# A change to a kernel

A Trainium2 kernel in raw Bass. Each change is traced through the code before it is run; then its result is given, and at the end why.

## The inputs

From the reference program:

~~~python
D_MODEL = 2048
BATCH = 1
SEQ = 256
DEPTH = 1
CHUNK = 64
Q_BLOCK = 128
FOX_HEADS = 8
FOX_HEAD_DIM = 128
DIFF_HEADS = 8
DIFF_QK_DIM = 64
DIFF_HEAD_DIM = 2 * DIFF_QK_DIM
ROPE_DIM = DIFF_QK_DIM // 4
ROPE_THETA = 500000.0
D_FF = 5504
CONV_WIDTH = 3
EPS = 1e-6
NEG_INF = -1e30
FOX_W = FOX_HEADS * FOX_HEAD_DIM
DIFF_W = DIFF_HEADS * DIFF_HEAD_DIM
MIX_W = FOX_W + DIFF_W
IN_COLS = 3 * FOX_W + FOX_HEADS + 3 * DIFF_W
kernel_name = "hybrid_fox_diffattn_convffn"
_drawn_inputs = setup_inputs
def setup_inputs(seed: int = 0) -> dict:
    key = jax.random.key(seed)
    ks = jax.random.split(key, 20)
    f32 = jnp.float32
    nrm = lambda k, shape, s: jax.random.normal(k, shape, f32) * s
    gain = lambda k, shape: 1.0 + 0.02 * jax.random.normal(k, shape, f32)
    return {
        "x": jax.random.normal(ks[0], (BATCH, SEQ, D_MODEL), f32),
        "norm1_g": gain(ks[1], (DEPTH, D_MODEL)),
        "w_in": nrm(ks[2], (DEPTH, D_MODEL, IN_COLS), D_MODEL ** -0.5),
        "b_forget": 3.0 + 0.5 * jax.random.normal(ks[3], (DEPTH, FOX_HEADS), f32),
        "fox_q_g": gain(ks[4], (DEPTH, FOX_HEAD_DIM)),
        "fox_k_g": gain(ks[5], (DEPTH, FOX_HEAD_DIM)),
        "diff_q_g": gain(ks[6], (DEPTH, DIFF_QK_DIM)),
        "diff_k_g": gain(ks[7], (DEPTH, DIFF_QK_DIM)),
        "lam_q1": nrm(ks[8], (DEPTH, DIFF_QK_DIM), 0.1),
        "lam_k1": nrm(ks[9], (DEPTH, DIFF_QK_DIM), 0.1),
        "lam_q2": nrm(ks[10], (DEPTH, DIFF_QK_DIM), 0.1),
        "lam_k2": nrm(ks[11], (DEPTH, DIFF_QK_DIM), 0.1),
        "diff_subln_g": gain(ks[12], (DEPTH, DIFF_HEAD_DIM)),
        "w_out": nrm(ks[13], (DEPTH, MIX_W, D_MODEL), MIX_W ** -0.5),
        "norm2_g": gain(ks[14], (DEPTH, D_MODEL)),
        "w_up": nrm(ks[15], (DEPTH, D_MODEL, 2 * D_FF), D_MODEL ** -0.5),
        "conv_w": nrm(ks[16], (DEPTH, CONV_WIDTH, 2 * D_FF), CONV_WIDTH ** -0.5),
        "conv_b": nrm(ks[17], (DEPTH, 2 * D_FF), 0.02),
        "w_down": nrm(ks[18], (DEPTH, D_FF, D_MODEL), D_FF ** -0.5),
    }
def setup_inputs(seed=0):
    import zlib
    import numpy as np
    out = dict(_drawn_inputs(seed))
    spreads = {}
    factors = {'norm1_g': 2.754,
     'fox_q_g': 8.0,
     'fox_k_g': 8.0,
     'diff_q_g': 4.749,
     'diff_k_g': 5.14,
     'lam_k1': 8.0,
     'lam_q2': 8.0,
     'diff_subln_g': 5.8,
     'norm2_g': 4.179,
     'conv_b': 4.385}
    for name, (base, spread) in spreads.items():
        noise = np.random.default_rng([zlib.crc32(name.encode()), seed]).standard_normal(out[name].shape)
        drawn = base * np.exp(spread * noise) if base else spread * noise
        out[name] = __import__('jax').numpy.asarray(drawn.astype(out[name].dtype))
    for name, factor in factors.items():
        out[name] = (out[name] * factor).astype(out[name].dtype)
    return out
~~~

## The kernel

This version passes the check below. Parts that the changes do not touch are left out, as marked.

~~~python
from contextlib import ExitStack
import numpy as np
import concourse.bass as bass
from concourse import mybir
F32 = mybir.dt.float32
F32R = mybir.dt.float32r
ALU = mybir.AluOpType
ACT = mybir.ActivationFunctionType
AX_X = mybir.AxisListType.X
P = 128
S, D, F = 256, 2048, 5504
H = 8
HD = 128
HEADS = 2 * H
M = S // P
KT = D // P
FT = F // P
QKV = 3 * HD
CHUNK, ROPE_HALF, DQK = 64, 8, 64
# ... lines 20 to 22 left out
RING = 4
PW = 1024
W0 = 2 * (QKV + H)
W1 = 2 * QKV
WARM_UP = 11
XW = 2 * S
IN_PIECES = 8 * HEADS
BATCH = 4
FULL = FT // BATCH
LAST = FT - FULL * BATCH
OUT_PIECES, UP_PIECES, DOWN_PIECES = KT * KT // 8, (FULL + 1) * KT, FT * KT // 8
OUT0 = IN_PIECES
UP0 = OUT0 + OUT_PIECES
UP_LAST0 = UP0 + FULL * KT
DOWN0 = UP0 + UP_PIECES
UW, LW = BATCH * P, LAST * P
UB = S + 2
# ... lines 40 to 43 left out
SROW = P + S
# ... lines 45 to 47 left out
R_DG, R_BF, R_LAM, R_FG, R_END = np.cumsum([0, 8 * 2 * ROPE_HALF // 2, M * H, 4 * DQK, 2 * HD]).tolist()
V_G1, V_G2, V_SG, V_DQ, V_DK, V_CW, V_END = np.cumsum([0, KT, KT, 1, 1, 1, 8 * FT]).tolist()
B_T, B_S, B_O = 4, 5, 7
UP_BANKS = [[2, 3, 6, 7], [0, 1, 4, 5]]
OUT_BANKS = [0, 1, 6, 3] + [4, 5, 0, 1] * 3
PAIR = [(h, b) for b in range(3) for h in (0, 1)] + [(0, 3)] + [(h, c - h) for c in range(4, 8) for h in (0, 1)] + [(1, 7)]
# ... lines 54 to 69 stand in the diff
        def sem(name):
            return ctx.enter_context(nc.semaphore(name))
        ps = ctx.enter_context(nc.psum_tensor("ps", [P, 8 * 512], F32))
        raw = sb("raw", RING * PW)
        w_hi = sb("w_hi", RING * PW, F32R)
# ... lines 75 to 87 left out
        with ExitStack() as att:
            def sa(name, cols, dt=F32, parts=P):
                return sb(name, cols, dt, parts, att)
# ... lines 91 to 95 left out
            row = sa("row", R_END)
            ones_row = sa("ones_row", S, F32, H)
            warm_r = sa("warm_r", 512, F32R)
            qkv = sa("qkv", 3 * M * QKV)
            sq = sa("sq", M * 2 * HD)
            qn = sa("qn", 2 * M * 2 * HD)
            ss, ss2, rs, rsg, nt8 = [sa(n, 8) for n in ("ss", "ss2", "rs", "rsg", "nt8")]
# ... lines 103 to 113 left out
            rl = sa("rl", 4)
# ... lines 115 to 119 left out
            cT = sa("cT", S, F32, H)
            cq = sa("cq", M * H)
            sg = sa("sg", 1)
            with ExitStack() as early:
                xtok = sb("xtok", M * D, stack=early)
# ... lines 125 to 130 stand in the diff
            qkT = sa("qkT", 512)
            qnT = sa("qnT", 512)
# ... lines 133 to 140 left out
        raw_landed = [sem(f"raw_landed{s}") for s in range(RING)]
# ... lines 142 to 155 left out
        hi_ready, split_done, piece_used = sem("hi_ready"), sem("split_done"), sem("piece_used")
        evac_done, z_evac = sem("evac_done"), sem("z_evac")
# ... lines 158 to 164 stand in the diff
        pt_done, pT_ready, pv_done = sem("pt_done"), sem("pT_ready"), sem("pv_done")
        osq_done, oturn_done, ors_done, onorm_done = sem("osq_done"), sem("oturn_done"), sem("ors_done"), sem("onorm_done")
        mixhi_done, mixlo_done = sem("mixhi_done"), sem("mixlo_done")
# ... lines 168 to 179 left out
        def bank(b, lo=0, n=512):
            return ps[:, b * 512 + lo:b * 512 + lo + n]
        def f32(ap):
# ... lines 183 to 188 stand in the diff
            return slot(raw, g % RING, w)
        def first_landed(g):
            return ahead_landed[g - RING] if RING <= g < RING + AHEAD else raw_landed[g % RING]
# ... lines 192 to 209 left out
        def x1_block(o, m, blk, at=0, n=BLOCK):
# ... lines 211 to 214 left out
        def _(sp):
# ... lines 216 to 221 left out
            for g, (h, b) in enumerate(PAIR):
# ... lines 223 to 226 left out
                if g and h == 0:
                    sp.dma_start(first_raw(g, W0), w0_d[b]).then_inc(first_landed(g), 16)
                if h == 1:
                    sp.dma_start(first_raw(g, W1), win_d[b * P:(b + 1) * P, :]).then_inc(first_landed(g), 16)
            for c in range(4):
                m, k = divmod(c, 2)
                sp.dma_start(xtok[:, c * PW:(c + 1) * PW], xtok_d[m][:, k * PW:(k + 1) * PW]).then_inc(xtok_landed[c], 16)
            sp.dma_start(row[:, 0:R_FG], row_d[0:1, 0:R_FG].partition_broadcast(P)).then_inc(row_landed, 16)
            def in_pieces(i):
                for b in range(RING):
                    sp.wait_ge(split_done, i * RING + (b - RING + 1))
                    sp.dma_start(slot(raw, b, W1), win_d[bass.ds(i * (RING * P) + (b - 8) * P, P), :]
                                 ).then_inc(raw_landed[b], 16)
            sp.dma_start(const[:, 0:C_EARLY], const_d[:, 0:C_EARLY]).then_inc(const_landed, 16)
            with sp.Fori(4, 15) as i:
                in_pieces(i)
            sp.wait_ge(c_ready, 1)
            sp.dma_start(c_d, cT[:]).then_inc(c_stored, 16)
            sp.dma_start(row[:, R_FG:R_END], row_d[0:1, R_FG:R_END].partition_broadcast(P)).then_inc(fox_landed, 16)
            sp.dma_start(const[:, C_FM:C_FM + P], const_d[:, C_EARLY:C_EARLY + P]).then_inc(fox_landed, 16)
            in_pieces(15)
            in_pieces(16)
            sp.wait_ge(c_stored, 16)
# ... lines 250 to 257 stand in the diff
                    for b in range(RING):
# ... lines 259 to 265 stand in the diff
                sp.wait_ge(split_done, g - RING + 1)
                sp.dma_start(slot(raw, g % RING), wrest_d[(g - IN_PIECES) * P:(g - IN_PIECES + 1) * P, :]
                             ).then_inc(raw_landed[g % RING], 16)
            def store(count, o, m, blk, at=0, n=BLOCK):
                sp.wait_ge(o_done, count)
                c = o * PW + blk * BLOCK + at
                sp.dma_start(out_d[m * P:(m + 1) * P, c:c + n], x1_block(o, m, blk, at, n)).then_inc(stored, 16)
# ... lines 273 to 278 left out
            sp.wait_ge(stored, 16 * 9)
        @block.tensor
        def _(pe):
# ... lines 282 to 295 left out
            def transposes(f, p, kind):
                pe.wait_ge(normed if kind == "fox" else rope_done, f)
                for i in range(2 * M):
                    qk, m = i // M, i % M
                    c = (p * M + m) * 2 * HD + qk * HD
# ... lines 301 to 307 stand in the diff
                        w = (qb + 1) * P
# ... lines 309 to 314 stand in the diff
                for i in range(3):
# ... lines 316 to 322 stand in the diff
                if kind == "fox":
                    pe.matmul(bank(B_O, 0, S), v[0], pT[:, 0:S], start=True, stop=False, skip_group_check=True)
                    pe.matmul(bank(B_O, P, P), v[1], pT[:, S:SROW], start=False, stop=True,
                              skip_group_check=True).then_inc(pv_done, 1)
                    return
                pe.matmul(bank(B_O, 0, P), pT[:, 0:P], v[0], start=True, stop=True, skip_group_check=True)
                pe.matmul(bank(B_O, P, P), pT[:, P:S], v[0], start=False, stop=False, skip_group_check=True)
                pe.matmul(bank(B_O, P, P), pT[:, S:SROW], v[1], start=False, stop=True,
                          skip_group_check=True).then_inc(pv_done, 1)
# ... lines 332 to 342 left out
            def attention_steps(f, p, kind, b, at):
# ... lines 344 to 350 stand in the diff
                    values(f, p, kind)
            def projection(f, par, b):
                pe.wait_ge(split_done, f * 8 + (b + 1))
                if b == 0:
                    pe.wait_ge(evac_done, f * 4 - 4)
                for k2 in range(2):
                    last = mm3_tokens(par, QKV, 2 * b + k2, b % RING, k2)
                last.then_inc(piece_used, 1)
            def frame(f, par, kind, at=None, trail=False, late=False, forget=False, spill=False):
                for b in range(8):
# ... lines 361 to 368 stand in the diff
                        pe.wait_ge(c_ready, 1)
                    attention_steps(f, 1 - par, kind, b, at)
                    if forget and b == FORGET_AT["turn"]:
                        forget_turn()
# ... lines 373 to 376 left out
            for g, (h, b) in enumerate(PAIR):
                for k2 in range(2):
                    if g < HALVED and k2 == 0:
                        pe.wait_ge(lo_first, g + 1)
                    else:
                        pe.wait_ge(split_done, g + 1)
# ... lines 383 to 401 left out
            for b in range(8):
# ... lines 403 to 405 left out
                if b == 3:
                    out_transposes(1)
                    pe.wait_ge(pT_ready, 2)
                    transposes(3, 0, "diff")
                if b == 4:
                    values(2, 1, "diff")
                    scores(3, "diff")
                if b == 6:
                    out_transposes(2)
                if b == 7:
# ... lines 416 to 423 stand in the diff
            frame(HEADS - 1, 1, "fox", BLOCK_AT, spill=True)
            for b in range(8):
                pe.wait_ge(split_done, OUT0 + b + 1)
                for t in (0, 1, 2, 4, 5, 6, 3, 7) if b == 0 else range(8):
                    kt, n = 2 * b + t // 4, t % 4
                    if b == 0 and t == 0:
                        pe.wait_ge(evac_done, 4 * (HEADS - 1))
                    if b == 0 and t == 3:
                        pe.wait_ge(evac_done, 4 * HEADS)
                    if kt >= KT - 2 and n == 0:
                        pe.wait_ge(mixlo_done, kt + 1)
                    mxt = mixed[:, kt * 2 * S:(kt + 1) * 2 * S]
# ... lines 436 to 441 stand in the diff
                if n >= 6:
                    pe.wait_ge(x1_done, n - 5 if n < 8 else n - 3)
                for b in range(2):
                    g = 8 + 2 * (n - 4) + b
                    pe.wait_ge(split_done, OUT0 + g + 1)
# ... lines 447 to 451 left out
            def up_piece(nb, k, banks, w):
                pe.wait_ge(split_done, nb * KT + (UP0 + k + 1))
# ... lines 454 to 523 left out
        def _(act):
# ... lines 525 to 538 left out
            def evacuate(used, par, slot_, scale=True):
# ... lines 540 to 544 left out
                for m in range(M):
                    act.activation(qkv[:, (slot_ * M + m) * QKV:(slot_ * M + m + 1) * QKV], bank(2 * par + m, 0, QKV),
                                   ACT.Copy, scale=scales[m]).then_inc(evac_done, 1)
            def guess_rsqrt(y, x, x_ready, ln_done, guess, count):
                act.wait_ge(x_ready, count)
                act.activation(y, x, ACT.Ln).then_inc(ln_done, 1)
# ... lines 551 to 571 stand in the diff
                    for qb in range(2):
                        lo, n = c * SROW + qb * P, P * (1 + qb)
                        i = 2 * c + qb
                        last = act.activation(s_sb[:, lo:lo + n], s_sb[:, lo:lo + n], ACT.Exp, bias=nmx[:, i:i + 1],
# ... lines 576 to 582 stand in the diff
                    act.activation(pT[:, S:SROW], bank(B_T, S, P), ACT.Copy, scale=r1[:, 1:2]).then_inc(pT_ready, 1)
                    return
                act.activation(pT[:], bank(B_T, 0, SROW), ACT.Copy).then_inc(pT_ready, 1)
            def mix_hi(f, kind):
                act.wait_ge(pv_done if kind == "fox" else oturn_done, f)
                if kind == "fox":
                    src, scale = bank(B_O, 0, S), 1.0
                else:
                    src, scale = bank(B_O, S, S), sg[:]
                act.activation(part(tile(mixed, f - 1, 2 * S, 2 * S), 0), by_half(src), ACT.Copy,
                               scale=scale).then_inc(mixhi_done, 1)
            def out_sums(f):
                act.wait_ge(pv_done, f)
# ... lines 596 to 601 left out
            def attention_steps(f, kind, b, at):
                if b == at.get("turn"):
                    copy_qkT(f, kind)
                if b == at["scores"]:
                    exps(f, kind)
                if b == at.get("probs"):
                    copy_pT(f)
                if b == at.get("values") and kind == "fox":
                    mix_hi(f, kind)
# ... lines 611 to 628 left out
            def head_norm(f, kind):
                n = 4 if kind == "fox" else 8
# ... lines 631 to 656 stand in the diff
                        forget_steps(b)
            def first_pair(g):
                h, b = PAIR[g]
                if g < HALVED:
                    half = (W1 if h else W0) // 2
                    for k in range(2):
# ... lines 663 to 666 left out
                        else:
                            act.wait_ge(raw_landed[g], 16)
                        act.activation(slot(w_hi, g, half, k * half), slot(raw, g, half, k * half),
                                       ACT.Copy).then_inc(hi_ready if k else hi_first, 1)
# ... lines 671 to 700 left out
                    exps(2, "diff")
# ... lines 702 to 712 left out
                    exps(1, "diff")
# ... lines 714 to 718 left out
            for b in range(8):
# ... lines 720 to 732 left out
                if b == 4:
                    out_sums(2)
                    out_guess(2)
                    exps(3, "diff")
                if b == 5:
                    mix_hi(2, "diff")
# ... lines 739 to 750 stand in the diff
                act.wait_ge(x1_done, n + 1)
                act.activation(part(tile(xs, n, 2 * S, 2 * S), 0), by_half(tile(xT, n)), ACT.Copy,
                               scale=tile(vec, n, 1, 1, V_G2)).then_inc(x1hi_done, 1)
                act.activation(sqt[:, par * S:(par + 1) * S], tile(xT, n), ACT.Square).then_inc(x1sq_done, 1)
# ... lines 755 to 760 stand in the diff
                split_hi(OUT0 + g, g % RING, OUT0 // RING + 1 + g // RING)
# ... lines 762 to 783 left out
            def move_up(pb, c, par, w):
                i, jj = divmod(c, 4)
# ... lines 786 to 791 left out
                src = utT[32 * i:32 * (i + 1), 0:2 * n * P].rearrange("p (m n j t) -> p m n j t", m=M, n=n, j=4)[:, :, :, jj]
                dst = uT[32 * jj:32 * (jj + 1), par * 2 * BATCH * UB:(par * 2 * BATCH + n) * UB].rearrange("p (n q) -> p n q", q=UB)
                dst = dst[:, :, 2:UB].rearrange("p n (m t) -> p m n t", m=M)[:, :, :, 32 * i:32 * (i + 1)]
# ... lines 795 to 880 left out
            def move_block(i, jj):
                src = x1_t[32 * i:32 * (i + 1), :].rearrange("p (n m t) -> p m n t", n=KT, m=M)[:, :, :, 32 * jj:32 * (jj + 1)]
                dst = x1_tok[32 * jj:32 * (jj + 1), :].rearrange("p (m n d) -> p m n d", n=KT, m=M)[:, :, :, 32 * i:32 * (i + 1)]
# ... lines 884 to 891 left out
        def _(dve):
# ... lines 893 to 902 left out
            def newton(out, x, y, t, guess, count, sq_done, half_done, done):
                dve.wait_ge(guess, count)
                dve.tensor_tensor(t, y, y, ALU.mult).then_inc(sq_done, 1)
                dve.wait_ge(sq_done, count)
                dve.scalar_tensor_tensor(out=t, in0=x, scalar=-0.5, in1=t, op0=ALU.mult, op1=ALU.mult).then_inc(half_done, 1)
                dve.wait_ge(half_done, count)
                dve.scalar_tensor_tensor(out=out, in0=t, scalar=1.5, in1=y, op0=ALU.add, op1=ALU.mult).then_inc(done, 1)
# ... lines 910 to 914 left out
            def norm_stats(f, kind, unscaled=False):
# ... lines 916 to 920 left out
                if unscaled:
# ... lines 922 to 924 left out
                                                 eps_q[:, m:m + 1], None, ALU.add)
# ... lines 926 to 932 stand in the diff
                newton(rs[:, 0:n], ss2[:, 0:n], rsg[:, 0:n], nt8[:, 0:n], rstd_guess, f, rstd_sq, rstd_half, rstd_done)
                dve.wait_ge(rstd_done, f)
                dve.wait_ge(evac_done, f * 4)
                if kind == "diff":
                    for m in range(M):
                        src = qkv[:, (v * M + m) * QKV:(v * M + m) * QKV + 2 * HD].rearrange("p (n w) -> p n w", w=w)
                        by = rs[:, m * 4:(m + 1) * 4].unsqueeze(2).to_broadcast([P, 4, w])
                        to = qn[:, (p * M + m) * 2 * HD:(p * M + m + 1) * 2 * HD].rearrange("p (n w) -> p n w", w=w)
                        last = dve.tensor_tensor(to, src, by, ALU.mult)
                    last.then_inc(normed, 1)
                    return
                if isinstance(f, int) and f == H + 1:
                    dve.wait_ge(fox_ready, 1)
# ... lines 946 to 960 stand in the diff
                    dve.wait_ge(head_bias, f)
                dve.wait_ge(s_done, f)
                n = 2 if kind == "fox" else 4
                for i in range(n):
                    c, lo, w = i // 2, (i % 2) * P, P * (1 + i % 2)
                    add = hbias[:, lo:lo + w] if kind == "fox" else const[:, C_DM + lo:C_DM + lo + w]
                    last = dve.tensor_tensor_reduce(out=s_sb[:, c * SROW + lo:c * SROW + lo + w], in0=bank(B_S + c, lo, w),
                                                    in1=add, scale=1.0, scalar=NEG, op0=ALU.add, op1=ALU.max,
                                                    accum_out=mx[:, i:i + 1])
# ... lines 970 to 983 stand in the diff
                dve.scalar_tensor_tensor(out=tile(le, f % 2, M, M), in0=lsum[:, 0:2], scalar=EPS, in1=lsum[:, 0:2], op0=ALU.mult,
                                         op1=ALU.mult)
                dve.wait_ge(recip_done, f)
                if first:
                    dve.wait_ge(lam_ready, 1)
                dve.scalar_tensor_tensor(out=rll[:], in0=lsum[:, 0:2], scalar=lams[:, 1:2], in1=rl[:, 2:4], op0=ALU.mult,
                                         op1=ALU.mult).then_inc(lrecip_done, 1)
                dve.wait_ge(lrecip_done, f)
                for qb in range(2):
                    lo, w = qb * P, P * (1 + qb)
                    last = dve.scalar_tensor_tensor(out=pd[:, lo:lo + w], in0=s_sb[:, SROW + lo:SROW + lo + w],
# ... lines 995 to 1000 stand in the diff
                                         op1=ALU.add).then_inc(ors_in, 1)
# ... lines 1002 to 1007 left out
            def mix_lo(f, kind):
                dve.wait_ge(mixhi_done, f)
                mxt = tile(mixed, f - 1, 2 * S, 2 * S)
                if kind == "fox":
                    dve.tensor_tensor(part(mxt, 1), by_half(bank(B_O, 0, S)), part(f32(mxt), 0),
                                      ALU.subtract).then_inc(mixlo_done, 1)
                else:
                    dve.scalar_tensor_tensor(out=part(mxt, 1), in0=by_half(bank(B_O, S, S)), scalar=sg[:],
                                             in1=part(f32(mxt), 0), op0=ALU.mult, op1=ALU.subtract).then_inc(mixlo_done, 1)
            def forget_bias(f):
                first = isinstance(f, int) and f == H + 1
# ... lines 1019 to 1021 left out
                for qb in range(2):
                    lo, w = qb * P, P * (1 + qb)
                    last = dve.scalar_tensor_tensor(out=hbias[:, lo:lo + w], in0=tile(cbc, f - (H + 1), w),
                                                    scalar=tile(cq, f - (H + 1), 1, M, qb),
                                                    in1=const[:, C_FM + lo:C_FM + lo + w], op0=ALU.subtract,
                                                    op1=ALU.add)
# ... lines 1028 to 1038 stand in the diff
                if kind == "fox" and b == 0:
                    forget_bias(f)
                if trail and b == TRAIL_AT["sums"]:
# ... lines 1042 to 1046 left out
            def parameters():
# ... lines 1048 to 1050 left out
                dve.scalar_tensor_tensor(out=qsc[:], in0=vec[:, V_DQ:V_DQ + 1], scalar=float(DQK) ** 0.5,
                                         in1=vec[:, V_DK:V_DK + 1], op0=ALU.mult, op1=ALU.mult).then_inc(gains_ready, 1)
# ... lines 1053 to 1072 left out
            def forget_logits():
                dve.wait_ge(z_evac, M)
                dve.tensor_tensor(z_part(1), z_part(0), row[:, R_BF:R_BF + M * H], ALU.add).then_inc(z_step, 1)
                dve.wait_ge(z_step, 1)
                dve.tensor_scalar(z_part(3), z_part(1), -1.0, None, ALU.mult).then_inc(z_step, 1)
# ... lines 1078 to 1087 left out
            def split_next(f, b, w=W1):
                split_lo(f * 8 + (b + 4), b % RING, w)
            def forget_steps(b):
                if b == FORGET_AT["logits"]:
# ... lines 1092 to 1109 stand in the diff
                        forget_steps(b)
            def first_pair(g):
# ... lines 1112 to 1114 left out
                if g < HALVED:
                    half = (W1 if h else W0) // 2
                    for k in range(2):
# ... lines 1118 to 1120 left out
                        dve.tensor_tensor(slot(w_lo, g, half, k * half), slot(raw, g, half, k * half),
                                          f32(slot(w_hi, g, half, k * half)),
                                          ALU.subtract).then_inc(split_done if k else lo_first, 1)
# ... lines 1124 to 1167 left out
            for b in range(8):
                if b == 4:
                    out_stats(2)
                    dve.wait_ge(p_ready, 2)
                    row_maxima(3, "diff")
                    norm_o(2)
                if b == 5:
                    dve.wait_ge(pt_done, 2)
# ... lines 1176 to 1184 left out
                    norm_o(1)
                split_next(3, b)
# ... lines 1187 to 1198 stand in the diff
                dve.tensor_tensor(u, by_parity(bank(b, S, S)), by_half(tile(xT, n)), ALU.add).then_inc(xu_done, 1)
                dve.wait_ge(xu_done, n + 1)
                dve.tensor_tensor(by_half(tile(xT, n)), by_parity(bank(b, 0, S)), u, ALU.add).then_inc(x1_done, 1)
            def x1_lo(n):
                dve.wait_ge(x1hi_done, n + 1)
                xst = tile(xs, n, 2 * S, 2 * S)
                dve.scalar_tensor_tensor(out=part(xst, 1), in0=by_half(tile(xT, n)), scalar=tile(vec, n, 1, 1, V_G2),
                                         in1=part(f32(xst), 0), op0=ALU.mult,
                                         op1=ALU.subtract).then_inc(h2_ready, 1)
# ... lines 1208 to 1214 stand in the diff
            def out_split(g):
                split_lo(OUT0 + g, g % RING)
            def out_tile(n):
                if n >= 4:
                    dve.wait_ge(piece_used, OUT0 + 2 * n + 2)
# ... lines 1220 to 1401 left out
def lay_out(x, norm1_g, w_in, b_forget, fox_q_g, fox_k_g, diff_q_g, diff_k_g, lam_q1, lam_k1, lam_q2, lam_k2,
# ... lines 1403 to 1437 left out
    turn = 2 * ROPE_HALF
    row = np.concatenate([dq[:turn], dq[:turn], dk[:turn], dk[:turn], b_forget[0], b_forget[0],
                          lam_q1[0], lam_k1[0], lam_q2[0], lam_k2[0], fox_q_g[0], fox_k_g[0]])[None]
    def turned(g, fill):
# ... lines 1442 to 1447 left out
    return dict(xT=f(xT), xtok=f(np.asarray(x)[0].reshape(M, P, D)), w0=f(head(0)), win=f(win), wrest=f(np.concatenate([out0, out1, up, down])), const=f(const),
                row=f(row), vec=f(vec))
# ... lines 1450 to 1459 left out
~~~

## The check

Each version is built for the chip and then run in the instruction-level simulator with its race detector on. The run must end, and the outputs must be finite and agree with the reference within bounds. A version can fail by a data race, a semaphore race, a deadlock, NaN or inf, wrong values, a read of memory that it has not written, or a refusal by the build. The simulator fills memory that was never written with NaN and refuses most reads of bytes that still belong to an earlier tile.

## Change 1, to the kernel above

~~~diff
--- before.py
+++ after.py
@@ -54,16 +54,17 @@
 X_BEFORE = (2, 4, 6, 7, 9, 11, 13)
 HALVED, AHEAD = 4, 8
 PAIR_END0 = PAIR.index((0, 7)) + 1
-BLOCK_AT = dict(scores=5, probs=7)
-MOVES = {1: (0, 4), 2: (4, 9), 3: (9, 14), 4: (14, 16)}
-FOX1_AT = dict(turn=2, scores=3, probs=6, values=7)
+BLOCK_AT = dict(scores=6)
+QK0, P_STOP = H + 1, HEADS - 1
 DIFF_AT = dict(turn=2, scores=3, probs=6, values=7)
 TRAIL_AT = dict(sums=1, norm=2, turn=4, hi=5, lo=6)
 CONV_TAIL = {11 + 3 * t: (FULL - 1, t, BATCH) for t in range(BATCH)} | {28 + 3 * t: (FULL, t, LAST) for t in range(LAST)}
 FORGET_AT = dict(scale=0, logits=0, exp=1, log=2, turn=3)
-OUT_AT = dict(turn=1, scores=2, probs=4, values=5)
+OUT_AT = dict(turn=0, scores=2, probs=4, values=5)
 def hybrid_layer_kernel(nc, xT_d, xtok_d, w0_d, win_d, wrest_d, const_d, row_d, vec_d, out_d):
     c_d = nc.dram_tensor("c_scratch", (H, S), F32, kind="Internal").ap()
+    qk_d = nc.dram_tensor("qk_scratch", (P, 2 * S), F32, kind="Internal").ap()
+    p_d = nc.dram_tensor("p_scratch", (P, SROW), F32, kind="Internal").ap()
     with ExitStack() as ctx:
         def sb(name, cols, dt=F32, parts=P, stack=ctx):
             return stack.enter_context(nc.sbuf_tensor(name, [parts, cols], dt))
@@ -125,6 +126,7 @@
             cbc = sa("cbc", H * S)
             s_sb = sa("s_sb", 2 * SROW)
             pd = sa("pd", SROW)
+            pdT = sa("pdT", SROW)
             pT = sa("pT", SROW)
             osq = sa("osq", S)
             on = sa("on", S)
@@ -158,7 +160,8 @@
         sumsq_done, rstd_half, rstd_done, normed = sem("sumsq_done"), sem("rstd_half"), sem("rstd_done"), sem("normed")
         gains_ready, gained = sem("gains_ready"), sem("gained")
         rope_prod, rope_done, trig_ready = sem("rope_prod"), sem("rope_done"), sem("trig_ready")
-        qk_turned = sem("qk_turned")
+        qk_turned, qk_stored, qk_landed = sem("qk_turned"), sem("qk_stored"), sem("qk_landed")
+        p_turned, p_stored, pT_landed = sem("p_turned"), sem("p_stored"), sem("pT_landed")
         tp_done, qkT_ready, s_done = sem("tp_done"), sem("qkT_ready"), sem("s_done")
         rowmax_done, negmax_done, exp_done = sem("rowmax_done"), sem("negmax_done"), sem("exp_done")
         recip_done, lrecip_done, map2_done, p_ready = sem("recip_done"), sem("lrecip_done"), sem("map2_done"), sem("p_ready")
@@ -183,6 +186,10 @@
             return ap.bitcast(F32)
         def slot(t, s, n=PW, at=0):
             return t[:, s * PW + at:s * PW + at + n]
+        def blocks_counted(f):
+            return f - (QK0 - 1)
+        def pe_turned(f):
+            return f - max(0, min(f, P_STOP - 1) - (QK0 - 1))
         def first_raw(g, w):
             if RING <= g < RING + AHEAD:
                 return raw_ahead[:, (g - RING) * W0:(g - RING) * W0 + w]
@@ -250,8 +257,52 @@
             sp.dma_start(cbc[:], c_d.rearrange("h s -> (h s)").partition_broadcast(P)).then_inc(cbc_landed, 16)
             sp.dma_start(cq[:], c_d.rearrange("h (m p) -> p (h m)", p=P), allow_slow_non_contiguous=True
                          ).then_inc(cq_landed, 16)
-            with sp.Fori(17, IN_PIECES // RING) as i:
+            with sp.Fori(17, 2 * QK0 + 1) as i:
                 in_pieces(i)
+            def one_piece(g):
+                sp.wait_ge(split_done, g - RING + 1)
+                if g < IN_PIECES:
+                    sp.dma_start(slot(raw, g % RING, W1), win_d[(g - 8) * P:(g - 7) * P, :]).then_inc(raw_landed[g % RING], 16)
+                else:
+                    sp.dma_start(slot(raw, g % RING), wrest_d[(g - IN_PIECES) * P:(g - IN_PIECES + 1) * P, :]
+                                 ).then_inc(raw_landed[g % RING], 16)
+            def store_p(f):
+                sp.wait_ge(p_turned, blocks_counted(f))
+                if f > QK0:
+                    sp.wait_ge(pT_landed, 64 * blocks_counted(f - 1))
+                sp.dma_start(p_d, pdT[:]).then_inc(p_stored, 16)
+            def load_pT(f):
+                sp.wait_ge(p_stored, 16 * blocks_counted(f))
+                sp.wait_ge(pv_done, f - 1)
+                for j in range(4):
+                    src = p_d[:, j * 3 * 32:(j + 1) * 3 * 32].rearrange("(i r) c -> r i c", i=4)
+                    sp.dma_start(pT[32 * j:32 * (j + 1), :].rearrange("r (i c) -> r i c", i=4), src).then_inc(pT_landed, 16)
+            def store_qk(f):
+                sp.wait_ge(qk_turned, blocks_counted(f))
+                if f > QK0:
+                    sp.wait_ge(qk_landed, 64 * blocks_counted(f - 1))
+                sp.dma_start(qk_d, qnT[:]).then_inc(qk_stored, 16)
+            def load_qkT(f):
+                sp.wait_ge(qk_stored, 16 * blocks_counted(f))
+                sp.wait_ge(s_done, f - 1)
+                for j in range(4):
+                    src = qk_d[:, j * 4 * 32:(j + 1) * 4 * 32].rearrange("(i r) c -> r i c", i=4)
+                    sp.dma_start(qkT[32 * j:32 * (j + 1), :].rearrange("r (i c) -> r i c", i=4), src).then_inc(qk_landed, 16)
+            one_piece(8 * QK0 + 4)
+            one_piece(8 * QK0 + 5)
+            for f in range(QK0, HEADS):
+                one_piece(8 * f + 6)
+                if f > QK0:
+                    store_p(f - 1)
+                    load_pT(f - 1)
+                store_qk(f)
+                one_piece(8 * f + 7)
+                one_piece(8 * f + 8)
+                load_qkT(f)
+                for g in range(8 * f + 9, 8 * f + 14):
+                    one_piece(g)
+            one_piece(OUT0 + 6)
+            one_piece(OUT0 + 7)
             sp.dma_start(vec[:, V_CW:V_END], vec_d[:, V_CW:V_END]).then_inc(conv_landed, 16)
             def rest_pieces(first, stop, w):
                 with sp.Fori(first // RING, stop // RING) as i:
@@ -259,7 +310,7 @@
                         sp.wait_ge(split_done, i * RING + (b - RING + 1))
                         sp.dma_start(slot(raw, b, w), wrest_d[bass.ds(i * (RING * P) + (b - IN_PIECES) * P, P), 0:w]
                                      ).then_inc(raw_landed[b], 16)
-            rest_pieces(IN_PIECES, UP_LAST0, PW)
+            rest_pieces(OUT0 + 8, UP_LAST0, PW)
             rest_pieces(UP_LAST0, DOWN0, 2 * LW)
             rest_pieces(DOWN0, ALL_PIECES, PW)
             for g in range(ALL_PIECES // RING * RING, ALL_PIECES):
@@ -301,7 +352,7 @@
                     last = pe.transpose(bank(B_T, i * P, P), qn[:, c:c + HD], ident)
                 last.then_inc(tp_done, 1)
             def scores(f, kind):
-                pe.wait_ge(qkT_ready, f)
+                pe.wait_ge(qkT_ready, H + 1 if isinstance(f, int) and f == HEADS else f)
                 rows = [slice(0, P)] if kind == "fox" else [slice(c * DQK, (c + 1) * DQK) for c in range(2)]
                 for qb in range(M):
                     for c, r in enumerate(rows):
@@ -309,6 +360,21 @@
                         last = pe.matmul(bank(B_S + c, qb * P, w), qkT[r, qb * P:(qb + 1) * P], qkT[r, S:S + w], start=True,
                                          stop=True, skip_group_check=True)
                 last.then_inc(s_done, 1)
+            def block_scores(f):
+                pe.wait_ge(qk_landed, f * 64 - 64 * (QK0 - 1))
+                turned = qkT[:].rearrange("p (u m n) -> p n m u", m=M, n=2)
+                for qb in range(M):
+                    last = pe.matmul(bank(B_S, qb * P, (qb + 1) * P), turned[:, 0, qb], turned[:, 1, 0:qb + 1], start=True,
+                                     stop=True, skip_group_check=True)
+                last.then_inc(s_done, 1)
+            def block_values(f, p):
+                pe.wait_ge(pT_landed, f * 64 - 64 * (QK0 - 1))
+                pe.wait_ge(mixlo_done, f - 1)
+                v = [qkv[:, (p * M + m) * QKV + 2 * HD:(p * M + m + 1) * QKV] for m in range(M)]
+                turned = pT[:].rearrange("p (i s t) -> p s i t", i=4, s=3)
+                pe.matmul(bank(B_O, 0, S), v[0], turned[:, 0:2], start=True, stop=False, skip_group_check=True)
+                pe.matmul(bank(B_O, P, P), v[1], turned[:, 2], start=False, stop=True,
+                          skip_group_check=True).then_inc(pv_done, 1)
             def prob_transposes(f, kind):
                 pe.wait_ge(p_ready, f)
                 src = s_sb if kind == "fox" else pd
@@ -316,7 +382,7 @@
                     last = pe.transpose(bank(B_T, i * P, P), src[:, i * P:(i + 1) * P], ident)
                 last.then_inc(pt_done, 1)
             def values(f, p, kind, first=False):
-                pe.wait_ge(pT_ready, f)
+                pe.wait_ge(pT_ready, pe_turned(f))
                 if not first:
                     pe.wait_ge(mixlo_done, f - 1)
                 v = [qkv[:, (p * M + m) * QKV + 2 * HD:(p * M + m + 1) * QKV] for m in range(M)]
@@ -344,7 +410,10 @@
                 if b == at.get("turn"):
                     transposes(f, p, kind)
                 if b == at["scores"]:
-                    scores(f, kind)
+                    if at is BLOCK_AT:
+                        block_scores(f)
+                    else:
+                        scores(f, kind)
                 if b == at.get("probs"):
                     prob_transposes(f, kind)
                 if b == at.get("values"):
@@ -361,8 +430,8 @@
                     projection(f, par, b)
                     if late and b == 1:
                         values(f - 1, par, "diff")
-                    if spill and b == 1:
-                        values(f - 1, par, "fox")
+                    if spill and b == 4:
+                        block_values(f - 1, par)
                     if trail and b == TRAIL_AT["turn"]:
                         out_transposes(f - 1)
                     if forget and b == at["probs"]:
@@ -416,8 +485,8 @@
                     prob_transposes(3, "diff")
             for f in range(4, H + 1):
                 frame(f, f % 2, "diff", DIFF_AT, trail=True, late=f == 4, forget=f == 5)
-            frame(H + 1, 1, "fox", FOX1_AT, trail=True)
-            frame(H + 2, 0, "fox", BLOCK_AT)
+            frame(H + 1, 1, "fox", BLOCK_AT, trail=True)
+            frame(H + 2, 0, "fox", BLOCK_AT, spill=True)
             with pe.Fori(H // 2 + 1, H - 1) as i:
                 frame(i * 2 + 1, 1, "fox", BLOCK_AT, spill=True)
                 frame(i * 2 + 2, 0, "fox", BLOCK_AT, spill=True)
@@ -436,6 +505,8 @@
                     last = mm3_features(OUT_BANKS[n], b % RING, t, mxt, kt == 0, kt == KT - 1)
                 last.then_inc(piece_used, 1)
                 if b == 1:
+                    prob_transposes(HEADS - 1, "fox")
+                if b == 2:
                     values(HEADS - 1, 0, "fox")
                 attention_steps(HEADS, 1, "fox", b, OUT_AT)
             for n in range(4, KT):
@@ -551,21 +622,12 @@
                 act.wait_ge(ln_done, count)
                 act.activation(y, y, ACT.Exp, scale=-0.5).then_inc(guess, 1)
             def copy_qkT(f, kind):
-                act.wait_ge(tp_done, H + 2 if isinstance(f, int) and f == HEADS else f)
+                act.wait_ge(tp_done, H + 1 if isinstance(f, int) and f == HEADS else f)
                 if kind == "fox":
                     act.activation(qkT[:], bank(B_T), ACT.Copy).then_inc(qkT_ready, 1)
                     return
                 act.activation(qkT[:, 0:S], bank(B_T, 0, S), ACT.Copy, scale=qsc[:])
                 act.activation(qkT[:, S:2 * S], bank(B_T, S, S), ACT.Copy).then_inc(qkT_ready, 1)
-            def move_qk(f, c):
-                i, jj = divmod(c, 4)
-                if c == 0:
-                    act.wait_ge(qk_turned, f - (H + 1))
-                src = qnT[32 * i:32 * (i + 1), :].rearrange("p (m n j t) -> p m n j t", m=M, n=2, j=4)[:, :, :, jj]
-                dst = qkT[32 * jj:32 * (jj + 1), :].rearrange("p (n m t) -> p m n t", n=2, m=M)[:, :, :, 32 * i:32 * (i + 1)]
-                last = act.activation(dst, src, ACT.Copy)
-                if c == 15:
-                    last.then_inc(qkT_ready, 1)
             def exps(f, kind):
                 act.wait_ge(negmax_done, f)
                 for c in range(1 if kind == "fox" else 2):
@@ -576,7 +638,7 @@
                                               accum_out=lsum[:, i:i + 1])
                 last.then_inc(exp_done, 1)
             def copy_pT(f, unscaled=False):
-                act.wait_ge(pt_done, f)
+                act.wait_ge(pt_done, pe_turned(f))
                 if unscaled:
                     act.wait_ge(r1_ready, 1)
                     act.activation(pT[:, 0:S], bank(B_T, 0, S), ACT.Copy, scale=r1[:, 0:1])
@@ -631,26 +693,15 @@
                 guess_rsqrt(rsg[:, 0:n], ss2[:, 0:n], rstd_in, rstd_ln, rstd_guess, f)
             def split_next(f, b, w=W1):
                 split_hi(f * 8 + (b + 4), b % RING, f * 2 + (2 + b // 4), w)
-            def frame(f, par, kind, next_kind, at=None, trail=False, last=False, forget=False, blocks=False, spill=False):
+            def frame(f, par, kind, next_kind, at=None, trail=False, last=False, forget=False, spill=False):
                 for b in range(8):
                     if b == 7:
                         evacuate(f * 8 + 8, par, par)
-                        if blocks:
-                            copy_pT(f)
-                        if next_kind == "diff":
-                            head_norm(f + 1, next_kind)
+                        head_norm(f + 1, next_kind)
                     split_next(f, b, PW if last and b >= 4 else W1)
-                    if b == 7 and next_kind == "fox":
-                        head_norm(f + 1, next_kind)
-                    if spill and b == 1:
+                    if spill and b == 4:
                         mix_hi(f - 1, "fox")
-                    if blocks:
-                        for c in range(*MOVES.get(b, (0, 0))):
-                            move_qk(f, c)
-                        if b == at["scores"]:
-                            exps(f, kind)
-                    else:
-                        attention_steps(f, kind, b, at)
+                    attention_steps(f, kind, b, at)
                     if trail:
                         trailing_steps(f, b)
                     if forget:
@@ -739,12 +790,12 @@
             act.wait_ge(z_raw, 1)
             for f in range(4, H + 1):
                 frame(f, f % 2, "diff", "diff" if f < H else "fox", DIFF_AT, trail=True, forget=f == 5)
-            frame(H + 1, 1, "fox", "fox", FOX1_AT, trail=True)
-            frame(H + 2, 0, "fox", "fox", BLOCK_AT, blocks=True)
+            frame(H + 1, 1, "fox", "fox", BLOCK_AT, trail=True)
+            frame(H + 2, 0, "fox", "fox", BLOCK_AT, spill=True)
             with act.Fori(H // 2 + 1, H - 1) as i:
-                frame(i * 2 + 1, 1, "fox", "fox", BLOCK_AT, blocks=True, spill=True)
-                frame(i * 2 + 2, 0, "fox", "fox", BLOCK_AT, blocks=True, spill=True)
-            frame(HEADS - 1, 1, "fox", "fox", BLOCK_AT, last=True, blocks=True, spill=True)
+                frame(i * 2 + 1, 1, "fox", "fox", BLOCK_AT, spill=True)
+                frame(i * 2 + 2, 0, "fox", "fox", BLOCK_AT, spill=True)
+            frame(HEADS - 1, 1, "fox", "fox", BLOCK_AT, last=True, spill=True)
             def x1_parts(n, par, first=False):
                 if not first:
                     act.wait_ge(x1sum_done, n - 1)
@@ -755,6 +806,8 @@
             for b in range(8):
                 split_hi(OUT0 + b + 4, b % RING, OUT0 // RING + 2 + b // 4)
                 if b == 1:
+                    copy_pT(HEADS - 1)
+                if b == 2:
                     mix_hi(HEADS - 1, "fox")
                 attention_steps(HEADS, "fox", b, OUT_AT)
             def out_split(g):
@@ -926,7 +979,7 @@
                     last.then_inc(rstd_in, 1)
                 else:
                     dve.tensor_scalar(ss2[:, 0:n], ss[:, 0:n], float(w * EPS), None, ALU.add).then_inc(rstd_in, 1)
-            def norm_apply(f, p, kind, v=None):
+            def norm_apply(f, p, kind, v=None, blocks=False):
                 n = 4 if kind == "fox" else 8
                 w = 2 * M * HD // n
                 v = p if v is None else v
@@ -946,15 +999,22 @@
                 for m in range(M):
                     for j in range(2):
                         src = qkv[:, (p * M + m) * QKV + j * w:(p * M + m) * QKV + (j + 1) * w]
+                        gain = row[:, R_FG + j * w:R_FG + (j + 1) * w]
                         i = m * 2 + j
-                        last = dve.scalar_tensor_tensor(
-                            out=qn[:, (p * 2 * M + i) * w:(p * 2 * M + i + 1) * w], in0=src, scalar=rs[:, i:i + 1],
-                            in1=row[:, R_FG + j * w:R_FG + (j + 1) * w], op0=ALU.mult, op1=ALU.mult)
+                        to = qn[:, (p * 2 * M + i) * w:(p * 2 * M + i + 1) * w]
+                        if blocks:
+                            src, gain = [a.rearrange("p (j t) -> p j t", j=4) for a in (src, gain)]
+                            to = qn[:, p * 2 * M * w:(p + 1) * 2 * M * w].rearrange("p (j n t) -> p n j t", j=4, n=2 * M)[:, i]
+                        last = dve.scalar_tensor_tensor(out=to, in0=src, scalar=rs[:, i:i + 1], in1=gain, op0=ALU.mult,
+                                                        op1=ALU.mult)
                 last.then_inc(normed, 1)
             def turn_qk(f, p):
                 dve.wait_ge(normed, f)
-                dve.wait_ge(qkT_ready, f - 1)
-                dve.transpose(qnT[:], qn[:, p * 2 * M * HD:(p + 1) * 2 * M * HD]).then_inc(qk_turned, 1)
+                if not (isinstance(f, int) and f == QK0):
+                    dve.wait_ge(qk_stored, f * 16 - 16 * QK0)
+                turned = qnT[:].rearrange("p (j t c) -> p j c t", j=4, c=2 * M)
+                dve.transpose(turned, qn[:, p * 2 * M * HD:(p + 1) * 2 * M * HD].rearrange("p (j c t) -> p j c t", j=4, c=2 * M)
+                              ).then_inc(qk_turned, 1)
             def row_maxima(f, kind):
                 dve.wait_ge(chunk_ready, 1)
                 if kind == "fox":
@@ -970,14 +1030,18 @@
                 last.then_inc(rowmax_done, 1)
                 dve.wait_ge(rowmax_done, f)
                 dve.tensor_scalar(nmx[:, 0:n], mx[:, 0:n], -1.0, None, ALU.mult).then_inc(negmax_done, 1)
-            def normalise(f, kind, first=False):
+            def normalise(f, kind, first=False, blocks=False):
                 dve.wait_ge(exp_done, f)
                 if kind == "fox":
                     dve.reciprocal(rl[:, 0:2], lsum[:, 0:2]).then_inc(recip_done, 1)
                     dve.wait_ge(recip_done, f)
                     for qb in range(2):
                         lo, w = qb * P, P * (1 + qb)
-                        last = dve.tensor_scalar(s_sb[:, lo:lo + w], s_sb[:, lo:lo + w], rl[:, qb:qb + 1], None, ALU.mult)
+                        src = to = s_sb[:, lo:lo + w]
+                        if blocks:
+                            src = src.rearrange("p (s j t) -> p s j t", j=4, t=32)
+                            to = pd[:].rearrange("p (j s t) -> p s j t", j=4, s=3)[:, qb:2 * qb + 1]
+                        last = dve.tensor_scalar(to, src, rl[:, qb:qb + 1], None, ALU.mult)
                     last.then_inc(p_ready, 1)
                     return
                 dve.reciprocal(rl[:, 2:4], lsum[:, 2:4]).then_inc(recip_done, 1)
@@ -995,6 +1059,11 @@
                                                     scalar=rll[:, qb:qb + 1], in1=s_sb[:, lo:lo + w], op0=ALU.mult,
                                                     op1=ALU.add)
                 last.then_inc(p_ready, 1)
+            def turn_p(f):
+                dve.wait_ge(p_ready, f)
+                if not (isinstance(f, int) and f == QK0):
+                    dve.wait_ge(p_stored, f * 16 - 16 * QK0)
+                dve.transpose(pdT[:], pd[:]).then_inc(p_turned, 1)
             def out_stats(f):
                 dve.wait_ge(osq_done, f)
                 dve.scalar_tensor_tensor(out=oms[:], in0=oss[:], scalar=1.0 / HD, in1=tile(le, f % 2, M, M), op0=ALU.mult,
@@ -1028,11 +1097,11 @@
                 last.then_inc(head_bias, H + 1 if first else 1)
             def z_part(i):
                 return z[:, i * M * H:(i + 1) * M * H]
-            def before_split(f, kind, b, at, trail=False):
+            def before_split(f, kind, b, at, trail=False, p_blocks=False):
                 if b == at["scores"]:
                     row_maxima(f, kind)
                 if b == at["scores"] + 1:
-                    normalise(f, kind)
+                    normalise(f, kind, blocks=p_blocks)
                 if trail and b == TRAIL_AT["lo"]:
                     mix_lo(f - 1, "diff")
             def after_split(f, kind, b, at, trail=False):
@@ -1092,18 +1161,21 @@
                     forget_logits()
                 if b == FORGET_AT["turn"]:
                     forget_sums()
-            def frame(f, p, kind, next_kind, at=None, trail=False, last=False, forget=False, turn=False, spill=False):
+            def frame(f, p, kind, next_kind, at=None, trail=False, last=False, forget=False, turn=False, spill=False,
+                      p_blocks=False):
                 for b in range(8):
-                    before_split(f, kind, b, at, trail)
+                    before_split(f, kind, b, at, trail, p_blocks)
                     if b == 7:
                         norm_stats(f + 1, next_kind)
-                        norm_apply(f + 1, 1 - p, next_kind)
+                        if p_blocks:
+                            turn_p(f)
+                        norm_apply(f + 1, 1 - p, next_kind, blocks=turn)
                         if turn:
                             turn_qk(f + 1, 1 - p)
                     if forget and b == FORGET_AT["log"]:
                         forget_log()
                     split_next(f, b, PW if last and b >= 4 else W1)
-                    if spill and b == 1:
+                    if spill and b == 4:
                         mix_lo(f - 1, "fox")
                     after_split(f, kind, b, at, trail)
                     if forget:
@@ -1187,12 +1259,13 @@
                 if b == 2:
                     mix_lo(1, "diff")
             for f in range(4, H + 1):
-                frame(f, 1 - f % 2, "diff", "diff" if f < H else "fox", DIFF_AT, trail=True, forget=f == 5)
-            frame(H + 1, 0, "fox", "fox", FOX1_AT, trail=True, turn=True)
-            frame(H + 2, 1, "fox", "fox", BLOCK_AT, turn=True)
+                frame(f, 1 - f % 2, "diff", "diff" if f < H else "fox", DIFF_AT, trail=True, forget=f == 5,
+                      turn=f == H)
+            frame(H + 1, 0, "fox", "fox", BLOCK_AT, trail=True, turn=True, p_blocks=True)
+            frame(H + 2, 1, "fox", "fox", BLOCK_AT, turn=True, spill=True, p_blocks=True)
             with dve.Fori(H // 2 + 1, H - 1) as i:
-                frame(i * 2 + 1, 0, "fox", "fox", BLOCK_AT, turn=True, spill=True)
-                frame(i * 2 + 2, 1, "fox", "fox", BLOCK_AT, turn=True, spill=True)
+                frame(i * 2 + 1, 0, "fox", "fox", BLOCK_AT, turn=True, spill=True, p_blocks=True)
+                frame(i * 2 + 2, 1, "fox", "fox", BLOCK_AT, turn=True, spill=True, p_blocks=True)
             frame(HEADS - 1, 0, "fox", "fox", BLOCK_AT, last=True, spill=True)
             def x1_tile(n, b, par):
                 u = by_half(xu[:, par * S:(par + 1) * S])
@@ -1208,7 +1281,7 @@
             for b in range(8):
                 before_split(HEADS, "fox", b, OUT_AT)
                 split_lo(OUT0 + b + 4, b % RING)
-                if b == 1:
+                if b == 2:
                     mix_lo(HEADS - 1, "fox")
                 after_split(HEADS, "fox", b, OUT_AT)
             dve.wait_ge(piece_used, OUT0 + 8)
~~~

### Trace

1. The hunks in order.
- Constants: `BLOCK_AT` keeps only `scores=6`, `MOVES` and `FOX1_AT` go, `QK0=9` and `P_STOP=15` arrive, `OUT_AT` turn moves from 1 to 0. DRAM `qk_d`, `p_d` are added.
- Allocations: `pdT`, 384 fp32; semaphores `qk_stored`, `qk_landed`, `p_turned`, `p_stored`, `pT_landed`; helpers `blocks_counted`, `pe_turned`.
- SP: the last input pieces are unrolled around store/load of `qnT` and `pdT`; `rest_pieces` starts at 136.
- PE: `block_scores`, `block_values`, spill at b=4, head 15's `prob_transposes` at out b=1 and `values` at b=2.
- ACT: `move_qk` removed, `head_norm` order changed, `mix_hi` at b=4, `copy_pT(15)` at out b=1.
- DVE: blocked `norm_apply`, strided `turn_qk`, blocked `normalise`, `turn_p`, `mix_lo` at b=4 (out b=2).

2. Do the counters agree? `blocks_counted(9)=1`, `(15)=7`. `pe_turned(8)=8`, `pe_turned(15)=15-(14-8)=9`, `pe_turned(16)=10`. `pt_done` and `pT_ready` get one increment for each of heads 1 to 8, then 15, then 16: 8, 9, 10. `tp_done` and `qkT_ready` get heads 1 to 8, then 16: 9, equal to `H + 1`. These match.

3. Is the q/k layout right? Blocked `norm_apply` puts token p, feature 32j+t of part i=2m+qk at column 128j+32i+t. `turn_qk` writes block (j,c) to columns 128j+4t+c, so `qnT[32I+r, 128j+4t+c]` holds token 32I+t, feature 32j+r. `load_qkT` puts that at `qkT[32j+r, 128I+4t+c]`. `block_scores` reads `"p (u m n) -> p n m u"` with u=32I+t and c=2m+n: features on partitions, tokens along u. Values are right. The three free dims of `turn_qk`'s output fit the four-dim form the Trainium skill's SBUF page describes.

4. Is the probability layout right? Segments s=0,1,2 are (query 0, key 0), (1, 0), (1, 1). `[:, qb:2 * qb + 1]` on "p s j t" picks s=0, then s=1,2, with j the key block. After `dve.transpose`, `pdT[32I+r, 96j+32s+c]` is query 32I+c, key 32j+r. The load puts it at `pT[32j+r, 96I+32s+c]`, and `block_values` reads "p s i t": s 0:2 gives 256 queries against `v[0]`, s 2 the second half against `v[1]`. This is correct.

5. Are the scratch round trips ordered?
- f=9: `qk_turned` 1, store, `qk_stored` 16, `s_done` 8, four loads, `qk_landed` 64, which is PE's 9*64-64*8.
- f=10: `turn_qk` waits `qk_stored` 16 before rewriting `qnT`; `store_qk` waits `qk_landed` 64 before rewriting `qk_d`; loads wait `s_done` 9.
- f=15: PE waits 448, and seven loads of 64 arrive.
Load f+1 follows `s_done` f, which follows PE's own wait, so a later increment cannot meet an earlier wait. The p side runs f=9 to 14 with `p_stored`, `pT_landed` and `pv_done` in the same pattern; `turn_p(10)` waits 16 and `load_pT(14)` occurs in trip f=15. DMA order is taken only from full counts, as the DMA page demands.

6. Can SP's queue deadlock? `in_pieces` ends at piece 75, then 76 and 77. Trip 9: piece 78 waits split 75, `store_qk(9)` needs frame 8 b=7, 79 waits 76, 80 waits 77, then the load; pieces 81 to 85 wait up to 82, reached at frame 9 b=5. Trip 10: piece 86 waits 83 (frame 9 b=6); `store_p(9)` needs `turn_p(9)` at b=7, whose chain needs `qk_landed` 64, already loaded. DVE's split at b=7 is piece 83, already sent. Trip 15 ends with piece 133, then 134 and 135, and `rest_pieces` begins at 34*4=136. No piece is missed and no cycle appears.

7. What replaces the wait on `qkT_ready` and guards bank 5? `block_scores(10)` overwrites `B_S` after `row_maxima(9)`. The projection of frame 10 b=6 waits for piece 86, split by DVE in frame 10 b=2, after `row_maxima(9)`. Bank 7 is guarded by `mixlo_done` f-1 in `block_values`. `pd` for f=9 was last read by PE for head 8, before `s_done` 9.

8. The tail, bank 4 (`B_T`). Out loop b=0 on PE: eight `mm3_features`, `piece_used`, then `attention_steps(HEADS, 1, "fox", 0, OUT_AT)` with turn=0, so `transposes(16)` fills all 512 columns of bank 4 and raises `tp_done` to 9. ACT b=0 runs `split_hi(OUT0 + 4...)`, then `copy_qkT`: wait `tp_done` 9, read `bank(B_T)`, then increment `qkT_ready` to 9.

PE b=1: wait `split_done` OUT0+2, eight `mm3_features`, `piece_used`, then `prob_transposes(15)`. Its whole guard is `pe.wait_ge(p_ready, f)` with f=15, after which it writes `bank(B_T, i * P, P)` for i=0,1,2, columns 0 to 383 of the same bank. What orders this write after ACT's read?

9. Candidates, each tested.
- `p_ready` 15 comes from `normalise(15)` on DVE in frame 15 b=7, before the out loop. It says nothing of `copy_qkT(16)`.
- `split_done` OUT0+2 covers piece 129, split by DVE in frame 15 b=5. That is earlier too.
- `evac_done` 4*HEADS at b=0 is ACT's evacuation in frame 15 b=7, which precedes `copy_qkT` in ACT's queue.
- `mixlo_done` is waited for kt >= 14, which is b=7, and in `values`, at b=2 at the earliest.
- `scores(16)`, holding the `qkT_ready` wait, is at b=2 and comes after.
- ACT's `copy_pT(15)` at b=1 follows `copy_qkT` in its queue, but it waits on PE's `pt_done`; that orders ACT after PE, not the reverse.
`transposes`, `prob_transposes` and `attention_steps` are fully printed and, apart from `normed` 16 in `transposes`, raised by DVE in frame 15 b=7, contain no other wait. `mm3_features` is left out; a wait on `qkT_ready` there is not shown.

So PE may overwrite bank 4 while ACT is still reading it. The same bank and partitions are used by two engines, which the Trainium skill's PSUM page calls a collision that hardware does not arbitrate. Before the change, `scores` with its `qkT_ready` wait stood between turn and probs in every frame with these steps; here `prob_transposes(15)` stands between turn 0 and scores 2.

10. The remaining tail: `copy_pT(15)` waits `pt_done` 9, which also follows `block_values(14)`, so `pT` is safe. `prob_transposes(16)` at b=4 follows `values(15)`, which waited `pT_ready` 9. `row_maxima(16)` overwrites `s_sb` only after `s_done` 16, later on PE than `prob_transposes(15)`. `copy_qkT(16)` overwrites `qkT` after `tp_done` 9, later than `block_scores(15)`. These close.

11. Weighing. Layouts, counts and SP's order hold, and `pdT` adds only 1.5 KiB. One fault remains: PE's write of bank 4 in `prob_transposes(15)` is unordered with ACT's read in `copy_qkT(16)`. With the race detector on, missing order should be reported even where timing favours the copy. The forecast is a data race on PSUM bank 4 in the output projection; the doubt is whether an omitted helper carries a wait.

Verdict before the run: it fails with a data race (chance of passing: 13 in 100).

### Result

The version failed with a data race.

~~~text
PsumBankConflict: PSUM bank conflict (core 0): Activation READ(ps) and the earlier PE WRITE(ps) both use PSUM bank 4, partitions 0-31, and nothing orders them: the earlier instruction is PE instruction #1742 and engine Activation is only synchronized with PE instructions through #1723.
Prior Instruction I-2456 :  PE Matmult out=[dt.float32@ps_set+2304:[[4096, 128], [1, 128]]] in=[dt.float32@const_set+64:[[960, 128], [1, 128]], dt.float32@s_sb_set+256:[[768, 128], [1, 128]]] start_tensor_calc=True stop_tensor_calc=True is_transpose=True tile_size=(128, 128) tile_position=(0, 0)  update:S[pt_done]++1
Current Instruction I-6569 : ACT Activation wait:S[tp_done]>=9 out=[dt.float32@qkT_set:[[512, 128], [1, 512]]] in=[dt.float32@ps_set+2048:[[4096, 128], [1, 512]], 0, 1, 0] func=ActivationFunctionType.Copy  update:S[qkT_ready]++1
~~~

## Trying a fix

Steps 8 and 9 found this: the earlier PE write is `prob_transposes(15)`, block 2 at 2304; the Activation read is `copy_qkT(16)`, waiting `tp_done` 9. PE must wait for `qkT_ready` 9 before that write; waiting at the call leaves the new schedule in place.

~~~diff
--- before.py
+++ after.py
@@ -506,4 +506,5 @@
                 last.then_inc(piece_used, 1)
                 if b == 1:
+                    pe.wait_ge(qkT_ready, H + 1)
                     prob_transposes(HEADS - 1, "fox")
                 if b == 2:
~~~

The ninth `qkT_ready` increment follows the copy out of bank 4, so the wait places all three blocks after that read. ACT reaches the copy from PE's b=0 `piece_used` and `tp_done`, both issued before the new wait, so no cycle appears. Heads 1 to 8 and 16 supply exactly nine increments. The remaining risk is a fault in the scratch transfers or left-out tail lines that this message hid. Chance of passing: 85 in 100.

The patched version passed the check.

The pass confirms that the added wait orders the write after the copy and causes no deadlock; the patched version was not run on a chip. It cures the fault and keeps the change whole. By the printed code, `turn=2` in `OUT_AT` would also order both uses of the bank; no run tested it. The forecast's route to the copy leaves out `split_hi`, whose lines are omitted; it likely needs a landed piece too.

## Why change 1 failed

The deciding rule, from the Trainium skill's PSUM page, is that accesses of two engines to one bank and quadrant must be ordered. Before the change, `values` at b=1 waited `pT_ready` ahead of `transposes` at turn=1, and `scores` waited `qkT_ready` ahead of the b=4 probabilities.

A chip is exposed too: the page says hardware does not arbitrate, and an early write would also replace q and the first half of k before the copy (not run).

The trace in hindsight. The forecast was right. Steps 8 and 9 decided it: the second writer of bank 4 found, then each earlier wait ruled out. The recount agrees: `pe_turned(15)` is 9, `tp_done` reaches 9, and `split_done` OUT0+2 is met by piece 129 in frame 15 b=5. Step 9 rested on the left-out `mm3_features`; the message settles that doubt, since it gives the PE write as the earlier of the two and says "nothing orders them"; a wait there for the copy would have put the write after the read. The closures of steps 3 to 7 fit the pass of the patched version, which keeps those lines. The trace named no second fault, and none showed.

To carry over. When a change moves a writer of a shared PSUM bank, list every writer of that bank in the new queue order and name, for each refill, what orders it after the previous reader; here the `qkT_ready` wait stood one step too late.
